# A change to a kernel

A Trainium2 kernel in Tile. Each change is traced through the code before it is run; then its result is given, and at the end why.

## The inputs

From the reference program:

~~~python
D_MODEL = 1024
BATCH = 1
SEQ = 256
DEPTH = 2
DEC_BATCH = 1
DEC_SEQ = 512
PAST_LEN = 128
N_META = 16
BLOCK = 128
WINDOW = 128
ROPE_THETA = 500000.0
MLA_HEADS = D_MODEL // 64
MLA_NOPE = 64
MLA_ROPE = 32
MLA_V = 64
MLA_KV_RANK = 4 * MLA_NOPE
MLA_Q_RANK = 3 * MLA_KV_RANK
GQA_Q_HEADS = 16
GQA_KV_HEADS = 4
GQA_GROUP = GQA_Q_HEADS // GQA_KV_HEADS
GQA_HEAD_DIM = D_MODEL // GQA_Q_HEADS
GQA_ROT = GQA_HEAD_DIM // 4
D_FF = 4 * D_MODEL
N_MLA_LAYERS = (DEPTH + 1) // 2
N_GQA_LAYERS = DEPTH // 2
DN_ALPHA = (2.0 * DEPTH) ** 0.25
DN_BETA = (8.0 * DEPTH) ** -0.25
LN_EPS = 1e-5
RMS_EPS = 1e-6
NEG_INF = -1e30
kernel_name = 'hybrid_mla_swa_sink_encoder'
_drawn_inputs = setup_inputs
def setup_inputs(seed: int = 0) -> dict:
    key = jax.random.key(seed)
    ks = jax.random.split(key, 20)
    def nrm(k, shape, scale):
        return jax.random.normal(k, shape, jnp.float32) * scale
    d = D_MODEL
    a, g = N_MLA_LAYERS, N_GQA_LAYERS
    qkv_out = (GQA_Q_HEADS + 2 * GQA_KV_HEADS) * GQA_HEAD_DIM
    return {
        'x_prompt': nrm(ks[0], (BATCH, SEQ, d), 1.0),
        'x_sample': nrm(ks[1], (DEC_BATCH, DEC_SEQ, d), 1.0),
        'meta_tokens': nrm(ks[2], (N_META, d), 1.0),
        'mla_w_in': nrm(ks[3], (a, d, MLA_Q_RANK + MLA_KV_RANK + MLA_ROPE), d ** -0.5),
        'mla_g_q': 1.0 + nrm(ks[4], (a, MLA_Q_RANK), 0.02),
        'mla_w_uq': nrm(ks[5], (a, MLA_Q_RANK, MLA_HEADS * (MLA_NOPE + MLA_ROPE)), MLA_Q_RANK ** -0.5),
        'mla_g_kv': 1.0 + nrm(ks[6], (a, MLA_KV_RANK), 0.02),
        'mla_w_ukv': nrm(ks[7], (a, MLA_KV_RANK, MLA_HEADS * (MLA_NOPE + MLA_V)), MLA_KV_RANK ** -0.5),
        'mla_w_o': nrm(ks[8], (a, MLA_HEADS * MLA_V, d), DN_BETA * (MLA_HEADS * MLA_V) ** -0.5),
        'gqa_w_qkv': nrm(ks[9], (g, d, qkv_out), d ** -0.5),
        'gqa_sink': nrm(ks[10], (g, GQA_Q_HEADS), 0.5),
        'gqa_w_o': nrm(ks[11], (g, GQA_Q_HEADS * GQA_HEAD_DIM, d), DN_BETA * (GQA_Q_HEADS * GQA_HEAD_DIM) ** -0.5),
        'mlp_w1': nrm(ks[12], (DEPTH, d, D_FF), d ** -0.5),
        'mlp_w2': nrm(ks[13], (DEPTH, D_FF, d), DN_BETA * D_FF ** -0.5),
        'ln1_g': 1.0 + nrm(ks[14], (DEPTH, d), 0.02),
        'ln1_b': nrm(ks[15], (DEPTH, d), 0.02),
        'ln2_g': 1.0 + nrm(ks[16], (DEPTH, d), 0.02),
        'ln2_b': nrm(ks[17], (DEPTH, d), 0.02),
    }
def setup_inputs(seed=0):
    import zlib
    import numpy as np
    out = dict(_drawn_inputs(seed))
    spreads = {}
    factors = {'meta_tokens': 3.944, 'mla_g_q': 8.0, 'mla_g_kv': 8.0, 'gqa_sink': 22.857}
    for name, (base, spread) in spreads.items():
        noise = np.random.default_rng([zlib.crc32(name.encode()), seed]).standard_normal(out[name].shape)
        drawn = base * np.exp(spread * noise) if base else spread * noise
        out[name] = __import__('jax').numpy.asarray(drawn.astype(out[name].dtype))
    for name, factor in factors.items():
        out[name] = (out[name] * factor).astype(out[name].dtype)
    return out
~~~

## The kernel

This version passes the check below. Parts that the changes do not touch are left out, as marked.

~~~python
import math
from contextlib import ExitStack
from types import SimpleNamespace
import numpy as np
import concourse.bass as bass
import concourse.tile as tile
from concourse import mybir
from concourse._compat import with_exitstack
from concourse.masks import make_identity
F32 = mybir.dt.float32
F32R = mybir.dt.float32r
AF = mybir.ActivationFunctionType
# ... lines 13 to 15 left out
P = 128
D = 1024
NT = 800
META = 16
HALF = 400
# ... lines 21 to 62 left out
        self.tag, self.make, self.t, self.left, self.fresh, self.after = tag, make, t, 0, True, ()
# ... lines 64 to 76 left out
        h.after = set()
# ... lines 78 to 83 left out
    def task(self, engine, cost, run, reads=(), writes=(), new=(), port=False, ends=(), other=None):
        n, deps, held = len(self.tasks), set(), {}
        for x in (*reads, *writes):
            while isinstance(x, tuple):
                x = x[0]
            if isinstance(x, Held):
                held[id(x)] = x
        for h in new:
            self.turns[h.tag].append(h)
        for x in reads:
            w, r = self.last.setdefault(x, [[], []])
            deps.update(w)
            r.append(n)
        for x in writes:
            w, r = self.last.setdefault(x, [[], []])
            deps.update(r or w)
            self.last[x] = [[n], []]
        for h in held.values():
            h.left += 1
            deps.update(h.after)
        for h in ends:
            h.after.add(n)
        self.tasks.append((engine, cost, run, deps - {n}, list(held.values()), port or engine == "POOL"))
        self.ways.append([(engine, cost, run)] + ([other] if other else []))
# ... lines 108 to 119 left out
        at = {id(h): h.t for v in self.given.values() for h in v}
# ... lines 121 to 182 left out
        after = [[] for _ in range(n)]
# ... lines 184 to 223 left out
        self.begin, self.at, self.took = best[1:]
# ... lines 225 to 247 left out
class Weights:
# ... lines 249 to 254 left out
    def load(self, parts=1):
        nc = self.nc
        i = self.next
        key, src, n, where = self.specs[i]
# ... lines 259 to 294 left out
def tile_encoder(ctx: ExitStack, tc: tile.TileContext, ins: dict, y):
    nc = tc.nc
    V, S, G = nc.vector, nc.scalar, nc.gpsimd
# ... lines 298 to 340 left out
    def use(key, src, n=1024, where=None):
# ... lines 342 to 349 left out
    def mm3(out, lh, ll, rh, rl, start, stop, **kw):
        nc.tensor.matmul(out, lh, rh, start=start, stop=False, **kw)
        nc.tensor.matmul(out, lh, rl, start=False, stop=False, **kw)
        nc.tensor.matmul(out, ll, rh, start=False, stop=stop, **kw)
# ... lines 354 to 369 left out
        S.activation(out, out, AF.Sqrt, bias=eps, scale=D / count)
# ... lines 371 to 393 left out
    with ExitStack() as st:
# ... lines 395 to 451 left out
        def pair_weights(o):
# ... lines 453 to 459 left out
            def parts_to(dst, src):
                hi, lo = [dst[:, i].rearrange("p (k m) -> p k m", m=P) for i in range(2)]
# ... lines 462 to 515 left out
        def pair(o, u, w22, steps):
# ... lines 517 to 521 left out
            X, Y, Z = [ps_w(f"in{n}{o}")[:, :HALF] for n in "xyz"]
# ... lines 523 to 581 left out
    DVE, ACT, POOL = lambda n: 150 + 1.05 * n, lambda n: 170 + 0.835 * n, lambda n: 185 + 1.67 * n
    MM = {400: 183, 384: 174, 272: 126, 264: 122, 256: 119}
    def both(*names):
        return [(x, y) for x in names for y in ("hi", "lo")]
# ... lines 586 to 590 left out
        def split_to(out, view, name, reads, n, ends=()):
# ... lines 592 to 596 left out
        def weights(src, nm, tag="wsp", make=None):
# ... lines 598 to 607 left out
        def layer_norm(nm, hf, z, n, gi, bi, ss, out, name, tag, st=(), ends=()):
# ... lines 609 to 628 left out
                def run():
                    for i in range(n // g):
                        nc.tensor.matmul(sb.t[:g, i : i + 1], v.t[:, i * g : (i + 1) * g], ones, start=True, stop=True)
# ... lines 632 to 636 left out
                def run():
                    for i in range(n // g):
                        nc.tensor.matmul(rb.t[:, i * g : (i + 1) * g], rst[:g, i : i + 1].to_broadcast([g, P]), ident[:g, :g], start=True, stop=True)
# ... lines 640 to 665 left out
    Q, K = [
# ... lines 667 to 693 left out
    def attention0():
        plan = Plan(
            {"wsp": NWSP, "wraw": WRAW, "w": 4, "s": 2, "qy": 2, "qsh": 2, "v0": 2, "v1": 2, "nm": 6, "rs": 6, "p": PROBS, "pt": 2, "ptm": 2, "sqa": 6, "xr": 3},
            {
                "wsp": lambda k: WSP[k],
                "w": lambda k: ps_w(f"wa_{k}"),
                "s": lambda k: ps_s(f"sa_{k}"),
# ... lines 701 to 703 left out
        plan.busy = {"DVE": 1500.0, "ACT": 1500.0, "POOL": 6000.0}
        t = steps(plan)
        new, split_to, layer_norm = t.new, t.split_to, t.layer_norm
        st1 = plan.stage("output", open_output)
        st2 = plan.stage("hidden", open_hidden)
# ... lines 709 to 714 left out
        def project(w, nk, width, off, act, cols, n, name, ends=()):
# ... lines 716 to 771 left out
            def run():
                for b in (b0, b0 + 1):
                    o = (b - b0) * 256
                    for k in range(2):
                        a = c0 + META + b * P
                        r = [w.t[:, i, 512 + k * 256 : 768 + k * 256] for i in range(2)]
                        mm3(ps.t[:, o : o + 256], ckv[0][:, k, a : a + P], ckv[1][:, k, a : a + P], r[0], r[1], k == 0, k == 1)
# ... lines 779 to 785 left out
            def run():
                for k in range(2):
                    r = [w.t[:, i, 512 + k * 256 : 768 + k * 256] for i in range(2)]
                    mm3(ps.t[:META, :256], ckv[0][:, k, :META], ckv[1][:, k, :META], r[0], r[1], k == 0, k == 1)
# ... lines 790 to 795 left out
            def run():
                for i, (q0, qm) in enumerate(cols):
                    nc.tensor.matmul(st.t[:qm, i : i + 1], ssq[:, q0 : q0 + qm], ones, start=True, stop=True)
# ... lines 799 to 823 left out
        def soft(s, p, u, j, c, es, no):
# ... lines 825 to 830 left out
            nm, rs = (new(x, lambda x=x: ap.tile([106, 2], F32, tag=x, name=f"{x}{nm_}", bufs=6)) for x in ("nm", "rs"))
# ... lines 832 to 835 left out
            def scores():
                i = 0
                for e in es:
                    rows = slice(0, 96) if e == 0 else slice(0, P)
# ... lines 840 to 857 left out
            else:
                plan.task("DVE", DVE(544), lambda: V.tensor_reduce(nm.t[:qm], ps.t[:qm, :2, :T], axis=AX.X, op=ALU.max, negate=True), reads=[ps], writes=[nm], new=[nm])
                plan.task("DVE", 210, lambda: V.tensor_scalar(nm.t[:qm], nm.t[:qm], sc, None, ALU.mult), reads=[nm, "rq"], writes=[nm])
                for e in range(2):
                    plan.task(
                        "ACT", 660,
                        lambda e=e: S.activation(pt.t[:qm, e, :T], ps.t[:qm, e, :T], AF.Exp, bias=nm.t[:qm, e : e + 1], scale=sc, accum_out=rs.t[:qm, e : e + 1]),
                        reads=[ps, nm, "exp"], writes=[(pt, e), (rs, e)], new=[pt, rs] if e == 0 else [],
                    )
                plan.task("DVE", 165, lambda: V.reciprocal(rs.t[:qm], rs.t[:qm]), reads=[(rs, 0), (rs, 1)], writes=[rs])
            for x, e in enumerate(es):
# ... lines 869 to 874 left out
                w = T - META
                if (s, e) in SCALE_DVE:
                    on, cost = "DVE", 220 + 0.52 * w
                    f = lambda row=row, r=r: V.tensor_scalar(row()[:, META:T], row()[:, META:T], r(), None, ALU.mult)
                else:
                    on, cost = "POOL", POOL(w)
                    f = lambda row=row, r=r, w=w: G.tensor_tensor(row()[:, META:T], row()[:, META:T], r().to_broadcast([qm, w]), ALU.mult)
                plan.task(on, cost, f, reads=[rs], writes=[(pt, x)], port=True)
            return pt
        def unit(s, p, u, no):
# ... lines 885 to 892 left out
            parts = [(j, c, es) for j, c in enumerate(UNITS[s][u]) for es in groups]
# ... lines 894 to 896 left out
            def turn(i):
# ... lines 898 to 901 left out
                def run():
                    if s == 1:
                        src = [pt.t[:qm].rearrange("p a b -> p (a b)")[:, META + k * P : META + (k + 1) * P] for k in range(4)]
                    else:
                        src = [pt.t[:qm, x, META + k * P : META + (k + 1) * P] for x in range(2) for k in range(2)]
                    for k in range(4):
                        nc.tensor.transpose(ps.t[:, k * qm : (k + 1) * qm], src[k], ident[:qm, :qm])
                plan.task("PE", 4 * 0.9 * qm, run, reads=[(pt, x) for x in range(len(es))], writes=[ps], new=[ps])
                def copy():
                    x = ps.t[:, : 4 * qm]
                    if s == 1:
                        return S.copy(PT.t[:, es[0], :, cols], x.rearrange("p (k q) -> p k q", q=qm))
                    return S.copy(PT.t[:, :, :2, cols], x.rearrange("p (e k q) -> p e k q", q=qm, e=2))
                plan.task("ACT", ACT(4 * qm), copy, reads=[ps], writes=[(PT, j, e) for e in es], new=[PT] if i == 0 else [])
            def tmeta():
                ps = new("w")
                def run():
                    for e in range(2):
                        nc.tensor.transpose(ps.t[:, e * qx : (e + 1) * qx], pk[e][:qx], ident[:qx, :qx])
                plan.task("PE", 200, run, reads=[("pk", no % 3, e, j) for e in range(2) for j in range(3)], writes=[ps], new=[ps])
                plan.task(
                    "ACT", ACT(2 * qx), lambda: S.copy(PTm.t[:, :, :qx], ps.t[:, : 2 * qx].rearrange("p (e q) -> p e q", q=qx)),
                    reads=[ps], writes=[PTm], new=[PTm],
                )
            def avs():
                vt, vm, ps = V_[s, g], vmz[g % 2], new("w")
                h0 = 128 * r
                def run():
                    av = ps.t
                    for k in range(nb):
                        for e in range(2):
                            nc.tensor.matmul(
                                av[64 * e : 64 * e + 64, :n],
                                vt.t[:, k, h0 + 64 * e : h0 + 64 * e + 64],
                                PT.t[:, e, k, :n],
                                start=k == 0, stop=False, skip_group_check=True,
                            )
                    for j, (qa, qm) in enumerate(ch):
                        for e in range(2):
                            nc.tensor.matmul(
                                av[64 * e : 64 * e + 64, qa - q0 : qa - q0 + qm],
                                vm[:, j, h0 + 64 * e : h0 + 64 * e + 64],
                                PTm.t[:, e, :qm],
                                start=False, stop=j == nq - 1, skip_group_check=True,
                            )
                reads = [*[(PT, j, e) for j in range(nq) for e in range(2)], PTm, *[(vt, b) for b in range(0, nb, 2)], *[("vm", g % 2, c) for c in range(3)]]
                plan.task("PE", nb * 1.69 * n + nq * 175 + 200, run, reads=reads, writes=[ps], new=[ps], ends=[st2])
                if s == 0:
                    cuts = [(0, 272, 0, 0)]
                elif u == 0:
                    cuts = [(0, META, 1, 128), (META, 144, 0, 272), (144, 272, 1, 0), (272, 318, 1, 144)]
                else:
                    cuts = [(318, 528, 1, 190)]
                for a, b, hf, d in cuts:
                    plan.task(
                        "ACT", ACT(b - a), lambda a=a, b=b, hf=hf, d=d: S.copy(acc[:, hf, p, d : d + b - a], ps.t[:, a - q0 : b - q0]),
# ... lines 958 to 964 left out
        def osplit(hf, k):
            split_to(
                lambda: (a0["O"][0][:, hf, k], a0["O"][1][:, hf, k]), lambda: acc[:, hf, k], ("o", hf, k), [st1, *pieces_of[hf, k]], HALF,
            )
        def residual(hf, o):
# ... lines 970 to 983 left out
            stages = [] if hf == 0 and o < 4 else [st2]
            plan.task(
                "SP", 1500, lambda: nc.sync.dma_start(view(), ins["xT1"][o, :, hf * HALF : (hf + 1) * HALF]),
                reads=stages, writes=[part_], new=[x] if fresh else [], ends=[] if stages else [st2],
# ... lines 988 to 990 left out
        def out_steps(hf, o):
# ... lines 992 to 996 left out
            def step(ks):
                def run():
                    O = a0["O"]
                    for k in ks:
                        a = k * P
                        mm3(view(), w.t[:, 0, a : a + P], w.t[:, 1, a : a + P], O[0][:, hf, k], O[1][:, hf, k], k == 0, k == 7)
                plan.task("PE", 3 * len(ks) * MM[HALF], run, reads=[w, *both(w, *[("o", hf, k) for k in ks])], writes=[ps], new=[ps] if ks[0] == 0 else [])
                if ks[-1] < 7:
                    return
                plan.task(
                    "DVE", DVE(HALF), lambda: V.scalar_tensor_tensor(z[:, o], x(), ALPHA, view(), ALU.mult, ALU.add),
                    reads=[ps, part_], writes=[("acc", hf, o)], ends=[] if stages else [st2],
                )
                if o:
                    on, e, cost = ("POOL", G, POOL(HALF)) if o < POOL_SUMS else ("DVE", V, DVE(HALF))
                    s = lambda: a0["late" if hf else "ss"]
                    plan.task(
                        on, cost, lambda: e.tensor_tensor(s(), z[:, 0] if o == 1 else s(), z[:, o], ALU.add),
                        reads=[("acc", hf, o), *([("acc", hf, 0)] if o == 1 else []), st2 if hf else st1], writes=[("ss", hf)], port=True,
# ... lines 1016 to 1030 left out
        for p in range(8):
            for s in (0, 1):
# ... lines 1033 to 1039 left out
                seq = [(f, tr, i == len(x[0]) - 1, x[2]) for x in units for i, (f, tr) in enumerate(zip(x[0], x[1]))]
# ... lines 1041 to 1056 left out
                for i, (f, tr, is_last, lt) in enumerate(seq):
# ... lines 1058 to 1091 left out
        mean, sums, scale = layer_norm("a0", 0, acc[:, 0], HALF, 0, 1, lambda: a0["ss"], lambda o: (a0["h"][0][:, 0, o], a0["h"][1][:, 0, o]), "h", "sqa", [st2])
# ... lines 1093 to 1110 left out
    def h2_tile(mp, nm, n):
        return mp.tile([P, 2, n], F32R, tag="h2", name=f"h2_{nm}", bufs=14)
    def mlp_middle(mp, sqp, late_sum, T, n, l, tiles, yt=None, txs=None, ends=None):
        plan = Plan(
            {"wsp": NWSP, "wraw": WRAW, "wx": 1, "w22": 1, "h2": 14, "sq": 6, "w": 8, "fo": 2, "fs": 1},
            {
                "h2": lambda k: h2_tile(mp, f"{l}_{k}", n),
                "sq": lambda k: sq_tile(sqp, f"{l}_{k}"),
                "wsp": spare([x for _, x in W.ready.values()]),
# ... lines 1120 to 1125 left out
        ENGINE = {"DVE": V, "POOL": G}
        plan.busy = {"DVE": 1300.0, "ACT": 300.0, "POOL": 300.0}
        st = plan.stage("end", lambda: open_end())
        c0 = (0, 0) if l == 0 else (META, 0)
        def new(tag, make=None):
            return plan.held(tag, make)
        def weights(nm):
            return new("wsp")
        def either(w, f, **kw):
            plan.task("POOL", POOL(w), lambda: f(G), other=("DVE", DVE(w), lambda: f(V)), **kw)
        def raw(src, nm, tag="wraw"):
            w = src.shape[-1]
            if tag == "wraw":
                r = new(tag, lambda: wp.tile([P, 1024], F32, tag="wraw", name=f"wraw{nm}", bufs=WRAW))
            else:
                r = new(tag, lambda: mp.tile([P, 1024], F32, tag=tag, name=f"{tag}{nm}", bufs=1))
            plan.task("SP", 3.6 * w, lambda: nc.sync.dma_start(r.t[:, :w], src), writes=[(r, 0), (r, 1)], new=[r])
            return r
        def bank(nm):
            return new("w")
        def tmp(nm):
# ... lines 1147 to 1150 left out
            def run():
                o, x, y = get()
                ENGINE[engine].tensor_tensor(o, x, y, op)
            plan.task(engine, cost, run, reads=[*a, *b], writes=out)
        def split_weights(dst, dc, src, sc):
            w = dc.stop - dc.start
            plan.task(
                "ACT", 210 + 0.82 * w, lambda: S.copy(dst.t[:, 0, dc], src.t[:, sc]),
                reads=parts(src, sc), writes=[(p, "hi") for p in parts(dst, dc)], new=[dst] if dst.fresh else [],
            )
            dst.fresh = False
            plan.task(
                "DVE", 160 + 1.04 * w,
                lambda: V.tensor_tensor(dst.t[:, 1, dc], src.t[:, sc], dst.t.bitcast(F32)[:, 0, dc], ALU.subtract),
                reads=[*parts(src, sc), *[(p, "hi") for p in parts(dst, dc)], dst], writes=[(p, "lo") for p in parts(dst, dc)], port=True,
            )
        def wparts(h, c):
            return [h, *[(p, x) for p in parts(h, c) for x in ("hi", "lo")]]
# ... lines 1169 to 1173 left out
        lo, hi = slice(0, 512), slice(512, 1024)
        def up_weights(j):
# ... lines 1176 to 1179 left out
            split_weights(ua, lo, a, lo)
            weight_add((a, lo), (a, lo), (b, lo), ALU.subtract, 512)
            weight_add((b, lo), (b, lo), (b, hi), ALU.add, 512)
            split_weights(ua, hi, b, lo)
            weight_add((b, lo), (b, hi), (a, lo), ALU.subtract, 512)
            split_weights(ub, lo, b, lo)
            weight_add((b, lo), (a, hi), (b, lo), ALU.subtract, 512)
            split_weights(ub, hi, b, lo)
            split_weights(uc, lo, a, lo)
            split_weights(uc, hi, a, hi)
            split_weights(w22, lo, b, hi)
            return ua, ub, uc, w22
        def split_hidden(c):
            d = new("h2")
            plan.task("ACT", 530, lambda: S.copy(d.t[:, 0], c.t[:, :n]), reads=[c], writes=[(d, "hi")], new=[d])
            plan.task(
                "DVE", 570, lambda: V.tensor_tensor(d.t[:, 1], c.t[:, :n], d.t.bitcast(F32)[:, 0], ALU.subtract),
                reads=[c, (d, "hi")], writes=[(d, "lo")], port=True,
# ... lines 1198 to 1217 left out
        def layer_norm():
            z = acc[:, 1]
            gi, bi = (0, 1) if l == 0 else (4, 5)
            pieces = [(0, HALF, 0)] if l == 0 else [(0, P, 0), (P + META, HALF, P)]
# ... lines 1222 to 1225 left out
            def mean():
                plan.task("PE", 690, lambda: nc.tensor.matmul(pm.t[:, :HALF], part, total.t, start=True, stop=True), reads=[total], writes=[pm], new=[pm])
                for o in range(8):
# ... lines 1229 to 1231 left out
                    if o > 1:
                        v = vs[o % 2]
                        on, cost = ("POOL", 852) if o in POOL_SQUARES else ("DVE", 570)
# ... lines 1235 to 1239 left out
                def run():
                    for i in range(4):
                        nc.tensor.matmul(st.t[:100, i : i + 1], v.t[:, i * 100 : (i + 1) * 100], ones, start=True, stop=True)
# ... lines 1243 to 1245 left out
            def scale():
                def run():
                    for i in range(4):
                        nc.tensor.matmul(rb.t[:, i * 100 : (i + 1) * 100], rst[:100, i : i + 1].to_broadcast([100, P]), ident[:100, :100], start=True, stop=True)
                plan.task("PE", 760, run, reads=["rst"], writes=[rb], new=[rb])
                for o in range(8):
                    key = ("acc", 1, o)
                    plan.task("DVE", 570, lambda o=o: V.tensor_tensor(z[:, o], z[:, o], rb.t[:, :HALF], ALU.mult), reads=[rb, key], writes=[key])
                    for a, b, d in pieces:
                        plan.task(
                            "ACT", 185 + 0.82 * (b - a),
                            lambda o=o, a=a, b=b, d=d: S.activation(z[:, o, d : d + b - a], z[:, o, a:b], AF.Identity, bias=gb[:, bi, o : o + 1], scale=gb[:, gi, o : o + 1]),
# ... lines 1258 to 1261 left out
        def split_in(X, at, src, name, reads):
            hi, lo = [x[at] for x in X]
            view = src if callable(src) else lambda: src
            plan.task("ACT", 530, lambda: S.copy(hi, view()), reads=reads, writes=[(name, "hi")])
            plan.task("DVE", 570, lambda: V.tensor_tensor(lo, view(), hi.bitcast(F32), ALU.subtract), reads=[*reads, (name, "hi")], writes=[(name, "lo")], port=True)
# ... lines 1267 to 1281 left out
        def acts(name, i, ks):
            return [((name, i, k), x) for k in ks for x in ("hi", "lo")]
        def up_slab(j, hf, w, steps=(range(8),), between=None):
            ps, d = bank(f"uf{l}_{j}{hf}"), tmp(f"f{l}_{j}{hf}")
            for i, ks in enumerate(steps):
                def run(ks=ks):
                    for k in ks:
                        a = k * P
                        mm3(ps.t[:, :n], w.t[:, 0, a : a + P], w.t[:, 1, a : a + P], h[0][:, hf, k, :n], h[1][:, hf, k, :n], k == 0, k == 7)
# ... lines 1291 to 1296 left out
        def residual():
            tr = {}
            def transposes(hf, q):
# ... lines 1300 to 1302 left out
                    def run(ps=ps, a=a):
                        for o in range(4):
                            nc.tensor.transpose(ps.t[:, o * P : (o + 1) * P], acc[:, hf, 4 * q + o, a : a + P], ident)
                    plan.task("PE", 460, run, reads=[("acc", hf, 4 * q + o) for o in range(4)], writes=[ps], new=[ps])
                for i, (t, x) in enumerate([(0, 0), (1, 0)] if q == 0 else [(2, 0), (0, 1), (1, 1), (2, 1)]):
# ... lines 1308 to 1316 left out
        def up_pair(j, operands, beside=None, over=()):
# ... lines 1318 to 1320 left out
            def product(ps, w, c, X, k0, start, stop, fresh):
                x = X[0]
                def run():
                    for k in range(4):
                        a = c.start + k * P
                        mm3(
                            ps.t[:, :n], w.t[:, 0, a : a + P], w.t[:, 1, a : a + P], x[0][:, k0 + k, :n], x[1][:, k0 + k, :n],
                            start and k == 0, stop and k == 3, skip_group_check=True,
                        )
                reads = [*wparts(w, c), *acts(X[1], X[2], range(k0, k0 + 4))]
                plan.task("PE", 12 * MM, run, reads=reads, writes=[ps], new=[ps] if fresh else [], ends=over)
            def copy(d, ps, f=AF.Copy):
                plan.task("ACT", 500, (lambda: S.copy(d.t[:, :n], ps.t[:, :n])) if f is AF.Copy else (lambda: S.activation(d.t[:, :n], ps.t[:, :n], f)), reads=[ps], writes=[d], new=[d])
# ... lines 1334 to 1345 left out
            X, Y, Z = bank(f"ux{l}_{j}"), bank(f"uy{l}_{j}"), bank(f"uz{l}_{j}")
# ... lines 1347 to 1353 left out
            product(X, ua, lo, B[1], 0, True, False, True)
            copy(a, X)
            product(Y, ua, hi, Ts[0], 0, True, False, True)
            copy(e, Y)
            product(X, ub, lo, Ts[1], 0, False, False, False)
            copy(b, X)
            product(Y, ub, hi, B[0], 4, False, True, False)
# ... lines 1361 to 1364 left out
            product(X, uc, lo, Ts[2], 0, False, False, False)
# ... lines 1366 to 1371 left out
            product(Z, uc, hi, B[1], 4, True, True, True)
# ... lines 1373 to 1380 left out
            product(X, w22, lo, B[0], 0, False, True, False)
            copy(r, X, AF.Relu)
# ... lines 1383 to 1387 left out
        def down_weights(g, npair):
            w = 512 * npair
            c = slice(0, w)
            src = ins[f"w2b_{l}"][g]
            A11, A21, A22 = (raw(src[x, :, :w], f"{l}d{g}{x}") for x in range(3))
# ... lines 1393 to 1401 left out
            A12 = raw(src[3, :, :w], f"{l}d{g}3", "wx" if l else "wraw")
# ... lines 1403 to 1420 left out
        def down_group(g, ops, pairs):
            W7 = {}
            X, Y, Z = ([bank(f"{x}{l}_{g}{q}") for q in range(NQ)] for x in "xyz")
            def part(x, banks, start, stop, r, hf, ps):
                w = W7[x]
                for q in range(NQ):
                    def run(q=q):
                        for p in ps:
                            op, s, e = ops[p], start and p == 0, stop and p == len(ops) - 1
                            if l == 0:
                                a = p * 512 + q * P
                                mm3(banks[q].t[:, :n], w.t[:, 0, a : a + P], w.t[:, 1, a : a + P], op[x].t[:, 0], op[x].t[:, 1], s, e, skip_group_check=True)
                            else:
                                a = slice(p * 512, (p + 1) * 512)
                                t = slice(q * P, (q + 1) * P)
                                mm3(banks[q].t, op[x].t[:, 0, t], op[x].t[:, 1, t], w.t[:, 0, a], w.t[:, 1, a], s, e, skip_group_check=True)
                    reads = [*wparts(w, slice(512 * ps[0], 512 * (ps[-1] + 1))), *[(ops[p][x], y) for p in ps for y in ("hi", "lo")]]
# ... lines 1438 to 1460 left out
        def down_first():
# ... lines 1462 to 1466 left out
            def reads(w, hf):
                return [*wparts(w, c), *[(F[k, hf], x) for k in range(4) for x in ("hi", "lo")]]
            if l == 0:
                for i in range(4):
                    w = tile(i)
                    for hf, oo in [(hf, oo) for hf in range(2) for oo in range(2)]:
                        ps, o = bank(f"da{i}{oo}{hf}"), 2 * i + oo
                        def run(w=w, ps=ps, hf=hf, oo=oo):
                            for k in range(4):
                                x, a = F[k, hf].t, k * 256 + oo * P
                                mm3(ps.t[:, :n], w.t[:, 0, a : a + P], w.t[:, 1, a : a + P], x[:, 0], x[:, 1], k == 0, k == 3)
# ... lines 1478 to 1480 left out
            for r in range(2):
                ws = [tile(2 * r + i) for i in range(2)]
                banks = {}
                for i, t in [(i, t) for t in range(6) for i in range(2)] if r == 0 else [(i, t) for a in (0, 3) for i in range(2) for t in range(a, a + 3)]:
# ... lines 1485 to 1491 left out
                    def run(w=ws[i], ps=banks[t], i=i, t=t):
                        tok = slice(t % 3 * P, (t % 3 + 1) * P)
                        for k in range(2):
                            x, a = F[2 * i + k, t // 3].t, slice(k * 512, k * 512 + 512)
                            mm3(ps.t, x[:, 0, tok], x[:, 1, tok], w.t[:, 0, a], w.t[:, 1, a], i == k == 0, i == k == 1, skip_group_check=True)
# ... lines 1497 to 1519 left out
        for g, js in enumerate(GROUPS):
# ... lines 1521 to 1527 left out
        def end(t):
# ... lines 1529 to 1537 left out
            def piece(i):
                c, ps = pieces[i], bank(f"e{t}{i}")
                r, w = c.start // 512, c.stop - c.start
                def run():
                    for k in range(4):
                        wk, a, x = last[2 * r + k // 2].t, k % 2 * 512 + c.start - 512 * r, tiles[LAST + k][hf].t
                        mm3(ps.t[:, :w], x[:, 0, tok], x[:, 1, tok], wk[:, 0, a : a + w], wk[:, 1, a : a + w], k == 0, k == 3)
                reads = [x for v in last[2 * r : 2 * r + 2] for x in wparts(v, slice(0, 1024))]
                reads += [(tiles[LAST + k][hf], x) for k in range(4) for x in ("hi", "lo")]
# ... lines 1547 to 1562 left out
            def norm():
                out, rs = new("fo", lambda: fin["pool"].tile([P, D], F32, tag="fo", name=f"fo{t}", bufs=2)), ("rs", t)
                if through:
                    stats = [("sm", t, i, a // 256) for i, c in enumerate(pieces) for a in range(c.start, c.stop, 256)]
# ... lines 1567 to 1582 left out
                for i, c in enumerate(pieces):
# ... lines 1584 to 1588 left out
                for i, c in enumerate(pieces):
# ... lines 1590 to 1607 left out
        else:
# ... lines 1609 to 1615 left out
            for t, (piece, norm, n_) in enumerate(steps_):
# ... lines 1617 to 1624 left out
        for i, w in enumerate(ahead):
# ... lines 1626 to 1637 left out
    H = [[xs[hf].tile([P, 8, HALF], F32R, tag=f"hb{hf}{i}", name=f"hb{hf}{i}") for i in range(2)] for hf in range(2)]
# ... lines 1639 to 1644 left out
    at = {}
    def open_projections():
# ... lines 1647 to 1649 left out
        at["Q"] = [qop.tile([P, 2, 2, NT], F32R, tag=f"q{i}", name=f"q1_{i}") for i in range(4)]
        at["K"] = [kvp.tile([P, 2, NT], F32R, tag=f"k1{i}", name=f"k1{i}") for i in range(2)]
        at["V"] = kvp.tile([P, 6, 256], F32, tag="v1", name="v1")
        at["Vm"] = kvp.tile([P, 2, 2, 2, 2, 64], F32, tag="vm1", name="vm1")
        G.memset(at["Vm"], 0.0)
# ... lines 1655 to 1680 left out
    def attention1():
        plan = Plan(
            {"wsp": NWSP, "wraw": WRAW, "wh": 1, "w": 8, "sqb": 6, "ssb": 1, "ssc": 1, "sqc": 6, "rt": 2, "sh": 1, "sma": 4, "smb": 3, "pta": 2, "ptb": 2,
             "rm": 4, "nm": 4, "rs": 4, "es": 4, "pk": 4, "ptm": 2, "mask": 1},
# ... lines 1685 to 1691 left out
        plan.busy = {"DVE": 700.0, "ACT": 700.0, "POOL": 300.0}
        t = steps(plan)
        new, split_to, weights, layer_norm = t.new, t.split_to, t.weights, t.layer_norm
        st1 = plan.stage("projections", open_projections)
        st2 = plan.stage("attention", open_attention)
        st3 = plan.stage("wide", open_wide)
# ... lines 1698 to 1701 left out
        def down(hf, o, between=None):
            w, ps, a0 = wd[o // 2], new("w"), o % 2 * P
            def run():
                for k in range(4):
                    t, a = tiles[LAST + k][hf], k * 256 + a0
                    mm3(ps.t[:, :HALF], w.t[:, 0, a : a + P], w.t[:, 1, a : a + P], t[:, 0], t[:, 1], k == 0, k == 3)
            plan.task("PE", 12 * MM[HALF], run, reads=[w, *both(w)], writes=[ps], new=[ps], ends=[st1])
            z = acc[:, hf]
            plan.task("DVE", DVE(HALF), lambda: V.tensor_tensor(z[:, o], z[:, o], ps.t[:, :HALF], ALU.add), reads=[ps], writes=[("acc", hf, o)])
            if o:
                sb_ = ssb[hf]
                if o == 1:
                    plan.task("POOL", POOL(HALF), lambda: G.tensor_tensor(sb_.t, z[:, 0], z[:, 1], ALU.add), reads=[("acc", hf, 0), ("acc", hf, 1)], writes=[("ss", hf), sb_], new=[sb_])
                else:
                    on, e, cost = ("POOL", G, POOL(HALF)) if o < POOL_SUMS else ("DVE", V, DVE(HALF))
                    plan.task(on, cost, lambda: e.tensor_tensor(sb_.t, sb_.t, z[:, o], ALU.add), reads=[("acc", hf, o), sb_], writes=[("ss", hf)], port=True)
        def out_b(hf):
            return lambda o: (H[hf][0][:, o], H[hf][1][:, o])
        mean0, sums0, scale0 = layer_norm("b0", 0, acc[:, 0], HALF, 2, 3, lambda: ssb[0].t, out_b(0), "H", "sqb", [ssb[0]], [st2])
        mean1, sums1, scale1 = layer_norm("b1", 1, acc[:, 1], HALF, 2, 3, lambda: ssb[1].t, out_b(1), "H", "sqb", [ssb[1]], [st2])
        made = set()
        def rope(kind, c, hf, w):
            c0 = META if kind == "q" and hf == 0 else 0
            n = HALF - c0
            ps = new("w")
            end = [st2, st3] if hf == 0 else [st3]
            cols = slice(hf * HALF + c0, (hf + 1) * HALF)
            def out():
                if kind == "q":
                    q = at["Q"][c // 2]
                    return q[:, 0, c % 2, cols], q[:, 1, c % 2, cols]
                return at["K"][0][:, c, cols], at["K"][1][:, c, cols]
            def step(ks):
                def run():
                    for k in ks:
                        a = k * P
                        mm3(ps.t[:, :n], w.t[:, 0, a : a + P], w.t[:, 1, a : a + P], H[hf][0][:, k, c0:], H[hf][1][:, k, c0:], k == 0, k == 7)
                plan.task("PE", 6 * MM[n], run, reads=[w, *both(w, *[("H", hf, k) for k in ks])], writes=[ps], new=[ps] if ks[0] == 0 else [], ends=end)
                if ks[-1] < 7:
                    return
                rt = new("rt", lambda: xs[1].tile([P, HALF], F32, tag="rt", name=f"rt{kind}{c}{hf}", bufs=2))
                sh = new("sh", lambda: xs[1].tile([P, HALF], F32, tag="sh", name=f"sh{kind}{c}{hf}", bufs=1))
                plan.task(
                    "DVE", DVE(n), lambda: V.tensor_tensor(rt.t[:, :n], ps.t[:, :n], cos1[hf][:, c0:], ALU.mult),
                    reads=[ps, ("rope", 0, hf)], writes=[rt], new=[rt], ends=end,
                )
                plan.task("DVE", DVE(n), lambda: V.stream_shuffle(sh.t[:, :n], ps.t[:, :n], SWAP8), reads=[ps], writes=[sh], new=[sh])
                plan.task(
                    "POOL", 197 + 2.1 * n, lambda: G.tensor_tensor(sh.t[:, :n], sh.t[:, :n], sin1[hf][:, c0:], ALU.mult),
                    reads=[sh, ("rope", 1, hf)], writes=[sh], ends=end,
                )
                plan.task("DVE", DVE(n), lambda: V.tensor_tensor(rt.t[:, :n], rt.t[:, :n], sh.t[:, :n], ALU.add), reads=[rt, sh], writes=[rt], port=True)
# ... lines 1754 to 1780 stand in the diff
            return steps
        mask = new("mask", lambda: at["c"].tile([P, MASK_W - MASK_OFF[1]], F32, tag="mask", name="mask"))
        def scores(cp, b):
            assert {("q", 2 * cp + i, b // 3) for i in range(2)} <= made
            q0, k0, w, mo, kbs, _ = BLOCKS[b]
            hf = b // 3
            gp2 = cp // 2
            wide = w == HALF
            nm_ = f"{cp}{b}"
            ap = lambda: at["c"]
            if wide:
                SM = new("smb", lambda: at["b"].tile([P, 4 * HALF], F32, tag="smb", name=f"smb{nm_}", bufs=3))
            else:
                SM = new("sma", lambda: at["a"].tile([P, 4 * 272 + 256], F32, tag="sma", name=f"sma{nm_}", bufs=4))
            rm, nm, rs, es = (new(x, lambda x=x: ap().tile([P, 4], F32, tag=x, name=f"{x}{nm_}", bufs=4)) for x in ("rm", "nm", "rs", "es"))
            pk = new("pk", lambda: ap().tile([P, P], F32, tag="pk", name=f"pk{nm_}", bufs=4))
            kh = sorted({0 if k0 < HALF else 1, 0 if k0 + w <= HALF else 1})
            stages = [st2, st3] if wide else [st2]
            sm = lambda: SM.t[:, : 4 * w].rearrange("p (i w) -> p i w", w=w)
            hs = slice(4 * cp, 4 * cp + 4)
            for ci in range(2):
                ps = [new("w") for _ in range(2)]
                def run(ci=ci, ps=ps):
                    Q, K = at["Q"][cp], at["K"]
                    for x, (i, j) in enumerate(((0, 0), (0, 1), (1, 0))):
                        for gi in range(2):
                            rows = slice(64 * gi, 64 * gi + 64)
                            nc.tensor.matmul(ps[gi].t[:, :w], Q[rows, i, ci, q0 : q0 + P], K[j][rows, gp2, k0 : k0 + w], start=x == 0, stop=x == 2)
                reads = both(("q", 2 * cp + ci, hf), *[("k", gp2, x) for x in kh])
                plan.task("PE", 3 * (120 if w == 272 else 181) + 100 * (1 - ci), run, reads=[st1, *reads], writes=ps, new=ps, ends=[st4])
                for gi in range(2):
                    i = 2 * gi + ci
                    def run(i=i, ps=ps[gi]):
                        mk = at["mask0"] if b == 0 else mask.t[:, MASK_OFF[b] - MASK_OFF[1] : MASK_OFF[b] - MASK_OFF[1] + w]
                        V.tensor_tensor_reduce(sm()[:, i], ps.t[:, :w], mk, 1.0, -3e38, ALU.add, ALU.max, rm.t[:, i : i + 1])
                    plan.task(
                        "DVE", 190 + 1.05 * w, run, reads=[ps[gi], *stages, *([mask] if b else [])], writes=[(SM, i), (rm, i)],
# ... lines 1818 to 1820 left out
            plan.task(
                "DVE", 160, lambda: V.scalar_tensor_tensor(nm.t, rm.t, -GSCALE, at["nsink"][:, hs], ALU.mult, ALU.min),
                reads=[(rm, i) for i in e4], writes=[nm], new=[nm], ends=[st4],
            )
            plan.task("DVE", 160, lambda: V.tensor_tensor(es.t, at["sink"][:, hs], nm.t, ALU.add), reads=[nm], writes=[es], new=[es])
            for i in e4:
                plan.task(
                    "ACT", 260 + 0.835 * w,
                    lambda i=i: S.activation(sm()[:, i], sm()[:, i], AF.Exp, bias=nm.t[:, i : i + 1], scale=GSCALE, accum_out=rs.t[:, i : i + 1]),
                    reads=[nm, (SM, i)], writes=[(SM, i), (rs, i)], new=[rs] if i == 0 else [], ends=[st4],
# ... lines 1831 to 1835 left out
            if mo + 32 > w:
                pad = [(SM, "pad")]
                plan.task("POOL", 150, lambda: G.memset(SM.t[:, 4 * w : 4 * w + 16], 0.0), writes=pad)
# ... lines 1839 to 1850 left out
            for i in e4:
                if i in GQA_POOL:
                    f = lambda i=i: G.tensor_tensor(sm()[:, i], sm()[:, i], rs.t[:, i : i + 1].to_broadcast([P, w]), ALU.mult)
                else:
                    f = lambda i=i: V.tensor_scalar(sm()[:, i], sm()[:, i], rs.t[:, i : i + 1], None, ALU.mult)
                on, cost = ("POOL", POOL(w)) if i in GQA_POOL else ("DVE", 220 + 0.52 * w)
                plan.task(on, cost, f, reads=[(rs, "r")], writes=[(SM, i)], port=True, ends=[st4])
            return SM, pk
        def transposes(cp, b, SM, pk):
# ... lines 1860 to 1862 left out
            slots = [(gi, k, ci) for gi in range(2) for k in range(nk) for ci in range(2)]
# ... lines 1864 to 1870 left out
            plan.task("ACT", ACT(P), lambda ps=ps: S.copy(PTm.t, ps.t[:, :P]), reads=[ps], writes=[PTm], new=[PTm], ends=[st4])
            for x, s0 in enumerate(range(0, len(slots), 4)):
                ps = new("w")
                def run(s0=s0, ps=ps):
                    for n, (gi, k, ci) in enumerate(slots[s0 : s0 + 4]):
                        a = (2 * gi + ci) * w + kbs[k][1]
                        nc.tensor.transpose(ps.t[:, n * P : (n + 1) * P], SM.t[:, a : a + P], ident)
                reads = [(SM, 2 * gi + ci) for gi, _, ci in slots[s0 : s0 + 4]]
                plan.task("PE", 440, run, reads=reads, writes=[ps], new=[ps], ends=[st4])
                plan.task("ACT", ACT(512), lambda s0=s0, ps=ps: S.copy(PT.t[:, s0 * P : s0 * P + 512], ps.t), reads=[ps], writes=[(PT, x)], new=[PT] if x == 0 else [], ends=[st4])
            return PT, PTm, nk
        def outputs(cp, b, PT, PTm, nk):
# ... lines 1883 to 1885 left out
            def run():
                av = ps.t
                for k in range(nk):
                    for gi in range(2):
                        gc = (2 * gp2 + gi) * 64
                        a = (gi * nk + k) * 256
                        nc.tensor.matmul(
                            av[64 * gi : 64 * gi + 64, :256], at["V"][:, kbs[k][0], gc : gc + 64], PT.t[:, a : a + 256],
                            start=k == 0, stop=False, skip_group_check=True,
                        )
                for ci in range(2):
                    for gi in range(2):
                        z = av[64 * gi : 64 * gi + 64, ci * P : (ci + 1) * P]
                        nc.tensor.matmul(z, at["Vm"][:, ms, gp2, ci, gi], PTm.t, start=False, stop=True, skip_group_check=True)
            reads = [*[(PT, x) for x in range(nk)], PTm, *[("v", k[0]) for k in kbs], *[("vm", ms, x) for x in range(4)]]
            plan.task("PE", 435 * (nk + 1) + 110, run, reads=reads, writes=[ps], new=[ps], ends=[st4])
            out = lambda: (at["Q"][cp][:, 0, :, q0 : q0 + P], at["Q"][cp][:, 1, :, q0 : q0 + P])
            split_to(out, lambda: ps.t[:, :256].rearrange("p (c q) -> p c q", q=P), ("o", cp, b), [ps], 256)
        ssc = new("ssc", lambda: at["q"].tile([P, HALF], F32, tag="ssc", name="ssc"))
        def project(hf, o, w):
            c0, n = (META, NH) if hf == 0 else (0, HALF)
            ps = new("w")
            z = acc[:, hf, :, c0:]
            def step(ks):
                def run():
                    cols = slice(hf * HALF + c0, (hf + 1) * HALF)
                    for k in ks:
                        a, O = k * P, at["Q"][k // 2]
                        mm3(ps.t[:, :n], w.t[:, 0, a : a + P], w.t[:, 1, a : a + P], O[:, 0, k % 2, cols], O[:, 1, k % 2, cols], k == 0, k == 7)
                reads = both(*[("o", cp, 3 * hf + b) for cp in {k // 2 for k in ks} for b in range(3)])
                plan.task("PE", 3 * len(ks) * MM[n], run, reads=[w, *both(w), *reads], writes=[ps], new=[ps] if ks[0] == 0 else [])
                if ks[-1] == 7:
                    plan.task("DVE", DVE(n), lambda: V.scalar_tensor_tensor(z[:, o], z[:, o], ALPHA, ps.t[:, :n], ALU.mult, ALU.add), reads=[ps], writes=[("acc", hf, o)])
                    if o:
                        on, e, cost = ("POOL", G, POOL(n)) if o < POOL_SUMS else ("DVE", V, DVE(n))
# ... lines 1921 to 1924 left out
                            on, cost, lambda: e.tensor_tensor(s(), z[:, 0] if o == 1 else s(), z[:, o], ALU.add),
                            reads=reads, writes=[*place, ("ss", 2 + hf)], new=place if hf == 0 and o == 1 else [], port=True,
                            )
            return [lambda ks=ks: step(ks) for ks in (range(k, k + 2) for k in range(0, 8, 2))]
        wq = lambda c, x="": weights(ins["w_q"][c], f"q{c}{x}")
        for hf in range(2):
            for x, t in enumerate((cos1, sin1)):
                plan.task("SP", 1400, lambda x=x, t=t, hf=hf: nc.sync.dma_start(t[hf], ins["rope1"][x][:, hf * HALF : (hf + 1) * HALF]), writes=[("rope", x, hf)])
        after0 = {0: mean0, 4: sums0, 5: scale0}
        for o in range(8):
            down(0, o)
        for o in range(8):
            down(1, o)
            if o in after0:
                after0[o]()
        two = [rope("q", c, 0, wq(c)) for c in range(2)]
        for f in [f for x in zip(*two) for f in x]:
            f()
# ... lines 1943 to 1957 stand in the diff
                    f()
        for c in range(2):
            w = weights(ins["w_k"][c], f"k{c}")
            for hf in range(2):
                for f in rope("k", c, hf, w):
                    f()
        plan.task("SP", 3700, lambda: nc.sync.dma_start(mask.t, ins["mask"][:, MASK_OFF[1] :]), reads=[st2], writes=[mask], new=[mask])
        behind = BEHIND_T + BEHIND_A
        def fill():
            wv = [weights(ins["w_v"][i], f"v{i}b") for i in range(2)]
            for f in values(1, wv):
                yield 24 * MM[256], f, 0
            for c in range(FIRST_Q):
                w = wq(c, "b")
                for f in rope("q", c, 1, w):
                    yield 6 * MM[HALF], f, 0
            for o in range(8):
                w = weights(ins["w_o1"][o], f"o0{o}")
                for i, f in enumerate(project(0, o, w)):
# ... lines 1977 to 2004 left out
        mean2, sums2, scale2 = layer_norm("c0", 0, acc[:, 0, :, META:], NH, 4, 5, lambda: ssc.t[:, :NH], lambda o: (at["h"][0][:, 0, o], at["h"][1][:, 0, o]), "h", "sqc", [ssc, st4])
        after1 = {(0, 3): mean2, (2, 2): sums2, (3, 0): scale2}
        for o in range(8):
            w = weights(ins["w_o1"][o], f"o1{o}")
            for i, f in enumerate(project(1, o, w)):
# ... lines 2010 to 2032 left out
    ends = ExitStack()
# ... lines 2034 to 2067 left out
def _layout(a):
# ... lines 2069 to 2092 left out
    wv = _cols(w[:, 1280:], 8)
    d["w_v"] = np.stack([wv[:, :4], wv[:, 4:]])
# ... lines 2095 to 2098 left out
    for l in range(2):
        d[f"w1_{l}"] = chunks(a["mlp_w1"][l])
        w2 = a["mlp_w2"][l]
        rows = lambda j, c=slice(None): w2[j * 128 : (j + 1) * 128, c]
# ... lines 2103 to 2105 left out
        else:
            halves = (slice(0, 512), slice(512, 1024))
            for x, j in (("a", 0), ("c", LAST)):
                d[f"w2{x}_1"] = np.stack([np.stack([rows(k, c), rows(k + 1, c)], axis=1) for c in halves for k in range(j, j + 4, 2)])
        w = np.zeros((len(GROUPS), 4, 128, 2, 512), np.float32)
        for g, js in enumerate(GROUPS):
            for p, j in enumerate(js):
                for x, (r, c) in enumerate(((0, 0), (1, 0), (1, 1), (0, 1))):
                    w[g, x, :, p] = rows(j + c, slice(r * 512, (r + 1) * 512))
# ... lines 2115 to 2126 left out
def kernel(**inputs):
# ... lines 2128 to 2133 left out
    for name, a in arrays.items():
        feed[f"in_{name}_dram"] = a
        ins[name] = nc.dram_tensor(f"in_{name}_dram", a.shape, mybir.dt.from_np(a.dtype), kind="ExternalInput").ap()
    y = nc.dram_tensor("out_dram", (768, D), F32, kind="ExternalOutput").ap()
# ... lines 2138 to 2142 left out
~~~

## The check

Each version is built for the chip and then run in the instruction-level simulator with its race detector on. The run must end, and the outputs must be finite and agree with the reference within bounds. A version can fail by a data race, a semaphore race, a deadlock, NaN or inf, wrong values, a read of memory that it has not written, or a refusal by the build. The simulator fills memory that was never written with NaN and refuses most reads of bytes that still belong to an earlier tile. Tile gives a tile its slot at its first write; tiles of one tag take their slots in the order in which the code first writes them, while other ready work may be reordered; a deadlock over slots is found when the kernel is built. The race detector takes semaphore waits and drains, with what follows from them, as order. Queue order serves between TensorE's matmuls and transposes, except in the row-tile case below; on another engine it does not order a compute instruction's write after an earlier compute instruction's read, whatever the distance. It also counts as data races, when nothing orders them, two engines on one PSUM bank and 32-partition quadrant, reads included; two matmuls from different row tiles of one tiling mode into one bank and quadrant; and two Pool instructions in which different Q7 cores both read or both write the same 16 partitions, the cores being counted from each operand's start partition. A wait on an engine's compute instruction covers its earlier compute instructions. Most reads of SBUF or PSUM bytes last written under another tensor's name are refused, padding included.

## Change 1, to the kernel above

~~~diff
--- before.py
+++ after.py
@@ -1754,27 +1754,38 @@
                 split_to(out, lambda: rt.t[:, :n], (kind, c, hf), [rt, st1], n, ends=[st3])
                 made.add((kind, c, hf))
             return [lambda ks=ks: step(ks) for ks in (range(k, k + 2) for k in range(0, 8, 2))]
+        def along(x):
+            return at["Q"][1][:, x, 1, HALF : HALF + 24 * META].rearrange("p (k m) -> p k m", m=3 * META)
+        def meta_along():
+            for x, nm in enumerate(("hi", "lo")):
+                for hf, a, b, d in ((0, 0, META, 0), (1, 128 - META, 128 + META, META)):
+                    plan.task(
+                        "POOL", POOL(8 * (b - a)), lambda x=x, hf=hf, a=a, b=b, d=d: G.tensor_copy(along(x)[:, :, d : d + b - a], H[hf][x][:, :, a:b]),
+                        reads=[st1, *[(("H", hf, k), nm) for k in range(8)]], writes=[("Hm", nm)], ends=[st2, st3] if hf == 0 else [st3],
+                    )
         def values(hf, wv):
             steps = []
-            for kind, i, a in [(("m", 0, 0), ("b", 0, 16), ("b", 1, 144), ("b", 2, 272)), (("b", 3, 0), ("m", 1, 128), ("b", 4, 144), ("b", 5, 272))][hf]:
+            for kind, i, a in [(("b", 0, 16), ("b", 1, 144), ("b", 2, 272)), (("m", 0, HALF), ("b", 3, 0), ("b", 4, 144), ("b", 5, 272))][hf]:
                 ps = new("w")
-                m = META if kind == "m" else P
-                def run(ps=ps, a=a, m=m):
+                m = 3 * META if kind == "m" else P
+                def run(ps=ps, a=a, m=m, kind=kind):
                     for k in range(8):
                         r = [wv[k // 4].t[:, x, (k % 4) * 256 : (k % 4 + 1) * 256] for x in range(2)]
-                        mm3(ps.t[:m, :256], H[hf][0][:, k, a : a + m], H[hf][1][:, k, a : a + m], r[0], r[1], k == 0, k == 7)
+                        l = [along(x)[:, k] if kind == "m" else H[hf][x][:, k, a : a + m] for x in range(2)]
+                        mm3(ps.t[:m, :256], l[0], l[1], r[0], r[1], k == 0, k == 7)
                 def step(kind=kind, i=i, ps=ps, run=run):
-                    reads = [*wv, *both(*wv), *both(*[("H", hf, k) for k in range(8)])]
+                    reads = [*wv, *both(*wv), *both(*[("H", hf, k) for k in range(8)]), *(both("Hm", ("q", 3, 1)) if kind == "m" else [])]
                     plan.task("PE", 24 * MM[256], run, reads=reads, writes=[ps], new=[ps], ends=[st2, st3] if hf == 0 else [st3])
                     if kind == "b":
                         plan.task("ACT", ACT(256), lambda: S.copy(at["V"][:, i], ps.t[:, :256]), reads=[ps, st1], writes=[("v", i)])
                         return
-                    for ci, gi in ((0, 0), (0, 1), (1, 0), (1, 1)):
+                    for i, ci, gi in [(i, ci, gi) for i in range(2) for ci in range(2) for gi in range(2)]:
                         x = 2 * ci + gi
                         rows = slice(32 * x, 32 * x + META)
-                        src = lambda: ps.t[:META, :256].rearrange("p (a b c) -> p a b c", a=2, b=2)
+                        r0 = 32 * i
+                        src = lambda r0=r0: ps.t[r0 : r0 + META, :256].rearrange("p (a b c) -> p a b c", a=2, b=2)
                         plan.task(
-                            "ACT", 290, lambda ci=ci, gi=gi, rows=rows: S.copy(at["Vm"][rows, i, :, ci, gi], src()[:, :, gi]),
+                            "ACT", 290, lambda i=i, ci=ci, gi=gi, rows=rows, src=src: S.copy(at["Vm"][rows, i, :, ci, gi], src()[:, :, gi]),
                             reads=[ps, st1], writes=[("vm", i, x)],
                         )
                 steps.append(step)
@@ -1943,15 +1954,16 @@
         wv = [weights(ins["w_v"][i], f"v{i}") for i in range(2)]
         for i, f in enumerate(values(0, wv)):
             f()
-            if i == 1:
+            if i == 0:
                 mean1()
+        meta_along()
         for c in range(2, 8):
             w = wq(c)
             for i, f in enumerate(rope("q", c, 0, w)):
                 f()
-                if (c, i) == (2, 0):
+                if (c, i) == (2, 1):
                     sums1()
-                if (c, i) == (2, 2):
+                if (c, i) == (2, 3):
                     scale1()
             if c >= FIRST_Q:
                 for f in rope("q", c, 1, w):
~~~

### Trace

1. The diff by hunk.
- `along(x)`: a new view of `at["Q"][1]`, plane x, second index 1, columns 400 to 783, seen as 8 blocks of 48.
- `meta_along()`: four Pool copies out of `H[0]` and `H[1]` into that view, under plan names `("Hm","hi")` and `("Hm","lo")`.
- `values`: half 0 loses its meta group. Half 1's meta group has m = 48 and takes its stationary from `along`, and it now fills both `i` planes of `Vm` from PSUM rows `r0 = 32 * i`.
- Call site: `mean1()` moves to i == 0; `meta_along()` is called after `values(0, wv)`; `sums1` and `scale1` move to (2, 1) and (2, 3).

2. Geometry of the gather. The tuple `(0, 0, META, 0)` copies H[0] columns 0 to 15 to block columns 0 to 15. The tuple `(1, 128 - META, 128 + META, META)` copies H[1] columns 112 to 143, which is 32 columns, to block columns 16 to 47. Block column 32 is therefore H[1] column 128, the column that the removed entry `("m", 1, 128)` used. For k = 0 the block covers columns 400 to 447 of Q, and for k = 7 columns 736 to 783. NT is 800, so the last column stays inside the plane `[P, 2, 2, NT]`. The indices agree.

3. Matmul shapes. For k = 0, 3 and 7, `l[0]` and `l[1]` are [128, 48] and `r` is [128, 256], with output `ps.t[:48, :256]`. K is 128, so only one row tile is involved. 256 fp32 values are 1 KiB of one bank. `mm3` starts on k == 0 and stops on k == 7 as one group. Legal.

4. Evacuation. For i = 0 the source is rows 0 to 15, and for i = 1 rows 32 to 47, both starting on a quadrant boundary. The destinations are `slice(32 * x, 32 * x + META)` for x = 0 to 3, that is rows 0, 32, 64 and 96. The loop sets `("vm", i, x)` for both i and all four x, eight names, the same ones that `outputs` reads as `("vm", ms, x)`. Does the late `src` capture go wrong? `src=src` and `r0=r0` are bound as defaults, so each task keeps its own rows. `Vm` padding comes from `G.memset(at["Vm"], 0.0)`. Closed.

5. Pool operands. The source and destination of each copy are SBUF tiles of F32R, all 128 partitions from partition 0, so core k reads and writes only its own sixteen. PSUM is not named. Two Pool copies of one plane write disjoint columns (0 to 15 and 16 to 47 of each block). Legal as operands.

6. The scratch bytes belong to query chunk c = 3 (c // 2 = 1, c % 2 = 1), half 1. Their later owner is `rope("q", 3, 1, ...)`, which writes them through `split_to` as `("q", 3, 1)`. The meta step reads `both("Hm", ("q", 3, 1))`, so a rope registered after it picks up a write-after-read edge. Whether it is registered after depends on `FIRST_Q`: in `fill`, `values(1, wv)` comes before `for c in range(FIRST_Q)`, but the main loop runs `rope("q", c, 1, w)` for c >= FIRST_Q earlier. The value of `FIRST_Q` is in lines left out, so this place stays open and carries no weight.

7. Who writes `H[1]` before the copy reads it? The plan's rule is in `task`. A read does `w, r = self.last.setdefault(x, [[], []])`, then `deps.update(w)` and `r.append(n)`. A write does `deps.update(r or w)`. Edges therefore follow registration order: a read whose name has no writer yet gets no edge, and the later writer is made to follow the reader.

8. Registration run by hand. `down(0, o)` for eight o, then `down(1, o)` with `mean0`, `sums0` and `scale0` at o = 0, 4, 5: the names `("H", 0, k)` have writers by then. Next come rope q chunks 0 and 1 of half 0, then `values(0, wv)`: i = 0 and `mean1()`, then i = 1 and i = 2. Then `meta_along()` registers four copies. Only afterwards does the c loop start: (2, 0) rope, (2, 1) rope and `sums1()`, (2, 2) rope, (2, 3) rope and `scale1()`.

9. Does `mean1` perhaps already write `H[1]`? `out_b(1)` supplies the hi and lo parts of the normalised value. That value needs the broadcast `rb` built from `rst`, which is built from the sums of the squares (`nc.tensor.matmul(sb.t[:g, i : i + 1], v.t[...], ones, ...)`). The body is partly left out, but the statistics are finished no earlier than `sums1`, and the broadcast comes after them. So the writes of `(("H", 1, k), nm)` are registered at (2, 3), after `meta_along()`.

10. Consequence for the hf = 1 copy. Its reads are `st1` and `(("H", k') ...)` for hf 1, with empty writer lists; its write `("Hm", nm)` makes it follow the hf = 0 copy. Nothing makes it follow `scale1`. On the contrary, each split writing `(("H", 1, k), nm)` finds this copy in `r` and must come after it. The plan thus places the copy ahead of H[1]'s writes on every schedule. Tile derives its dependencies from the order in which instructions are issued, so it will keep the read first rather than repair it.

11. Could that be a cycle instead? The copy needs `st1` and H[0]; `b1` carries `[ssb[1]]` and ends `[st2]`. The copy ends st3, and no printed line makes `scale1` a condition of `st1`. No cycle is visible.

12. What the bytes hold then. `H` is made by `xs[hf].tile([P, 8, HALF], F32R, tag=f"hb{hf}{i}", ...)` just before attention1, and the printed writer of half 1 is `out_b(1)`. A tile gets its slot at its first write, so the Pool copy reads a tile that nothing has written: either NaN fill or bytes of an earlier tile of `xs[1]`. Wrong finite values would need an earlier write to `H` itself, and no printed line makes one.

13. Weighing. The gather geometry, PSUM rows, Vm names and Pool operands hold. `FIRST_Q` is open. The decisive fault is `G.tensor_copy(along(x)..., H[1][x][:, :, 112:144])`, registered ahead of `scale1()`, which puts the read before the first write on every schedule. The forecast is a refused read of memory never written or still another tile's; a builder complaint about an unwritten tile, or wrong values, ranks behind.

Verdict before the run: it reads memory that it has not written, or goes out of bounds (chance of passing: 4 in 100).

### Result

The version read memory that it had not written, or went out of bounds.

~~~text
RuntimeError: Attempt to read data for sbuf tensor hb10_9547 (id: 674) accessed memory that's potentially conflicting with
  - h0_5178 (line 689, id: 544)
  - h1_5179 (line 689, id: 545)
~~~

## Trying a fix

Steps 8 to 10 found it, and step 12 the foreign bytes: hb10_9547 is H[1][0], read by the hf = 1 copy while h0_5178 and h1_5179 hold its bytes. The call must follow `scale1()` at (2, 3), still ahead of the task that reads `st2` for `mask`.

~~~diff
--- before.py
+++ after.py
@@ -1957,5 +1957,4 @@
             if i == 0:
                 mean1()
-        meta_along()
         for c in range(2, 8):
             w = wq(c)
@@ -1966,4 +1965,5 @@
                 if (c, i) == (2, 3):
                     scale1()
+                    meta_along()
             if c >= FIRST_Q:
                 for f in rope("q", c, 1, w):
~~~

The copies now find the eight `("H", 1, k)` writers in `self.last` and follow them, so H[1] is filled when read. The call adds no tile. Two left-out points weigh against it: a `FIRST_Q` of 3 or less would let `rope("q", 3, 1, w)` overwrite the gathered block before `values(1, wv)`, and `outputs` may be registered before the `("vm", 0, x)` writers that moved into `fill`. Either would give wrong values. A pass is likelier. Chance of passing: 77 in 100.

The patched version passed the check.

The pass confirms that the `H[1]` reads now follow their writers. It cures the fault; nothing was run on a chip. The moved hf = 0 copies lose only their earlier place in the plan, and no printed line shows another place to mend. The forecast's two risks did not show in the values checked. That the call must come "still ahead of the task that reads `st2` for `mask`" rests on left-out stage code and was not tested.

## Why change 1 failed

The rule comes from `task`: a read takes `deps.update(w)` from the writers registered so far, and a later write takes `deps.update(r or w)`. A read registered too early is therefore not merely loose; the plan reverses the order.

Before the change, half 1's meta group read `H[1]` directly in `values(1, wv)`, which `fill` registers after `scale1()`. Nothing protected the new copy.

A chip would be harmed too (not run). The same order would put foreign bytes into block columns 16 to 47. Columns 32 to 47 become the rows `r0 = 32` copied into `Vm` for i = 1.

The trace in hindsight. Steps 7 to 10 decided it, and they hold. The counts recheck: columns 400 to 783, H[1] columns 112 to 143, eight `("vm", i, x)` names. Step 9 rested on the partly unprinted `layer_norm`, and step 10's "on every schedule" on unprinted scheduler lines. Step 12's "earlier tile of `xs[1]`" guessed the pool wrongly; the message names the tiles whose bytes were involved, `h0_5178` and `h1_5179` of line 689. Step 6 left `FIRST_Q` open; the patched version keeps the gather ahead of `rope("q", 3, 1, ...)` and `values(1, wv)`, and the check accepts it, which says nothing about the chip.

To carry over. When a change adds a task that reads data under a plan that derives edges from registration order, check that the tasks writing each of its sources are registered before it.
